# A change to a kernel

A Trainium2 kernel in raw Bass. Each change is traced through the code before it is run; then its result is given, and at the end why.

## The inputs

From the reference program:

~~~python
D_MODEL = 2048
BATCH = 1
SEQ = 256
DEPTH = 2
D_MIX = D_MODEL
HEAD_DIM = 128
N_HEADS_A = 8
N_HEADS_B = 8
D_A = N_HEADS_A * HEAD_DIM
D_B = N_HEADS_B * HEAD_DIM
IDX_HEADS = 16
IDX_DIM = 64
TOPK_MAX = 256
Q_BLOCK = 128
RET_CHUNK = 128
N_BUCKETS = 32
MAX_EXACT = 16
MAX_DISTANCE = 128
ROPE_BASE = 10000.0
EPS = 1e-6
IN_SIZES = (D_A, HEAD_DIM, HEAD_DIM, D_A, IDX_HEADS * IDX_DIM, IDX_DIM, IDX_HEADS, D_B, D_B, D_B, D_B)
N_IN = 2 * D_A + 2 * HEAD_DIM + IDX_HEADS * IDX_DIM + IDX_DIM + IDX_HEADS + 4 * D_B
DEPTH_2 = 1
PLE_DIM = 256
D_CONV = D_MODEL // 2
CONV_K = 3
D_REC = D_MODEL // 2
HG_HEAD_DIM = 128
HG_HEADS = D_REC // HG_HEAD_DIM
HG_VDIM = D_REC // HG_HEADS
CHUNK = 64
LB_FLOOR = 1e-30
IN_SPLITS = [D_CONV, D_CONV, D_CONV, D_CONV,
             D_REC, D_REC, D_REC, D_REC,
             D_MODEL, D_MODEL]
IN_COLS = sum(IN_SPLITS)
_drawn_inputs = setup_inputs
def setup_inputs(seed=0):
    out = dict(first_inputs(seed))
    for name, value in second_inputs(seed + 1).items():
        if name != "x":
            out[name + "_2"] = value
    return out
def setup_inputs(seed=0):
    import zlib
    import numpy as np
    out = dict(_drawn_inputs(seed))
    spreads = {}
    factors = {'q_norm_gain': 8.0,
     'k_norm_gain': 8.0,
     'ret_norm_gain': 4.968,
     'norm_mix_g_2': 4.236,
     'hg_norm_g_2': 64.0,
     'ple_norm_g_2': 64.0,
     'final_norm_g_2': 7.743,
     'p_2': 8.0,
     'w_ple_gate_2': 8.0,
     'w_ple_proj_2': 8.0}
    for name, (base, spread) in spreads.items():
        noise = np.random.default_rng([zlib.crc32(name.encode()), seed]).standard_normal(out[name].shape)
        drawn = base * np.exp(spread * noise) if base else spread * noise
        out[name] = __import__('jax').numpy.asarray(drawn.astype(out[name].dtype))
    for name, factor in factors.items():
        out[name] = (out[name] * factor).astype(out[name].dtype)
    return out
~~~

## The kernel

This version passes the check below. Parts that the changes do not touch are left out, as marked.

~~~python
from contextlib import ExitStack, contextmanager
import math
import numpy as np
import concourse.bass as bass
from concourse import mybir
F32 = mybir.dt.float32
F32R = mybir.dt.float32r
BF16 = mybir.dt.bfloat16
I32 = mybir.dt.int32
U8 = mybir.dt.uint8
ALU = mybir.AluOpType
ACT = mybir.ActivationFunctionType
AX = mybir.AxisListType.X
ds = bass.ds
P = 128
D = 2048
S = 256
M = S // P
KT = D // P
DEPTH = 2
HD = 128
NH = 8
# ... lines 23 to 45 left out
C_ID = 0
# ... lines 47 to 55 left out
V1 = {"b_mod": (0, 96), "norm_gain": (96, 32)}
V2, _at = {}, 0
for _n, _k in (("c", 16), ("norm_mix_g_2", 16), ("hg_norm_g_2", 8), ("ple_norm_g_2", 16), ("conv_w_2", 24),
               ("lb_param_2", 8), ("ret_norm_gain", 16), ("q_norm_gain", 2), ("k_norm_gain", 2)):
    V2[_n] = (_at, _k)
    _at += _k
NV2 = _at
LEVELS = 7
KPG = P // NB
# ... lines 65 to 76 stand in the diff
    k[:, C_ID:C_ID + P] = np.eye(P)
    r = np.arange(P)
    k[:, C_MASK:C_MASK + P] = (r[None, :] >= r[:, None])
    k[:, C_MASK + P:C_MASK + 2 * P] = 1.0
    half = HD // 2
    k[:, C_INV:C_INV + half] = np.float32(10000.0) ** (-np.arange(half, dtype=np.float32) / np.float32(half))
    lg = np.log1p(-np.exp2(-5.0 - np.arange(NH)))
    for m in range(M):
# ... lines 85 to 98 left out
class Seen:
    def __init__(self, eng, sem, start=0):
        self.eng, self.sem, self.n, self.i, self.per, self.base = eng, sem, start, None, 0, 0
    def next(self, more=1):
        self.n += more
        return self.n + self.base if self.i is None else self.i * self.per + (self.base + self.n)
    def skip(self, n):
        self.n += n
    def ahead(self, n):
        v = self.next(n)
        self.n -= n
        return v
# ... lines 111 to 121 left out
def build(nc, x, c, positions, rel_bias, norm_gain, w_mod, b_mod, w_in, q_norm_gain, k_norm_gain, ret_norm_gain,
# ... lines 123 to 125 left out
    with ctx:
        def sb(name, shape, dt=F32):
            return ctx.enter_context(nc.sbuf_tensor(name, shape, dt))
        def sem(name):
            return ctx.enter_context(nc.semaphore(name))
        xres = sb("xres", [P, M, D])
        ht_hi = sb("ht_hi", [P, KT, S], F32R)
        ht_lo = sb("ht_lo", [P, KT, S], F32R)
        proj = sb("proj", [P, M, 8192])
        raw = sb("raw", [P, RAW, 4, CH])
        w_hi = sb("w_hi", [P, SPL, 2, CH], F32R)
        w_lo = sb("w_lo", [P, SPL, 2, CH], F32R)
# ... lines 138 to 142 left out
        acol = sb("acol", [P, DEPTH * KT])
# ... lines 144 to 152 left out
        ident = kst[:, C_ID:C_ID + P]
# ... lines 154 to 157 left out
        macc = scr[:, 3072:5120].rearrange("p (b e n) -> p b e n", b=2, e=2)
        macc_h = proj[:, :, 6144:7168].rearrange("p e (b n) -> p b e n", b=2)
        xs = proj[:, :, 0:D]
# ... lines 161 to 174 left out
        def xt(k, n=1):
            return proj[:, k // 8, D + k % 8 * S:D + (k % 8 + n) * S]
# ... lines 177 to 180 left out
        def v2(n, i=0, k=1):
            return vcol[:, P + V2[n][0] + i:P + V2[n][0] + i + k]
# ... lines 183 to 210 left out
        def level_views(dst, src, levels_of=range(LEVELS)):
            for n in levels_of:
                h = 64 >> n
                dv, sv = (a.rearrange("p (n two t) -> p n two t", two=2, t=h) for a in (dst[:, n, :], src))
                yield (n, (dv[:, :, 0, :], sv[:, :, 0, :]), (dv[:, :, 1, :], sv[:, :, 1, :]),
                       sv[:, :, 0, h - 1:h].broadcast_to([P, S // (2 * h), h]))
        def of_layer(l):
            return lambda k: (one(acol, l * KT + k), one(modc, l * 48 + k))
        def of_outputs(l):
            return lambda k: None if k < NH else v2("ret_norm_gain", l * NH + k - NH)
        def gains(name):
            return lambda k: v2(name, k)
        acc = ctx.enter_context(nc.psum_tensor("acc", [P, 2, M, CH], F32))
        tps = ctx.enter_context(nc.psum_tensor("tps", [P, 2, CH], F32))
        sps = ctx.enter_context(nc.psum_tensor("sps", [P, 2, CH], F32))
        key_cols, bias_cols = sps[:, 0, :], sps[:, 1, :]
        gates = nc.dram_tensor("gates", (DEPTH * KT, P), F32, kind="Internal").ap()
        embedded = nc.dram_tensor("embedded", (S, D), F32, kind="Internal").ap()
        p_in = proj[:, :, 2304:2560]
        pt_hi, pt_lo = ht_hi[:, 4:6, :], ht_lo[:, 4:6, :]
# ... lines 231 to 242 left out
        raw_landed = [sem(f"raw_landed{j}") for j in range(RAW)]
        hi_ready = sem("hi_ready")
        raw_read = sem("raw_read")
        split_used = sem("split_used")
        acc_taken = sem("acc_taken")
# ... lines 248 to 252 left out
        mod_summed = sem("mod_summed")
# ... lines 254 to 258 left out
        gate_out = sem("gate_out")
        gate_bc = sem("gate_bc")
        s_levels = sem("s_levels")
        rb_zeroed = sem("rb_zeroed")
        buckets_ready = sem("buckets_ready")
        pick_ready = sem("pick_ready")
        xs_ready = sem("xs_ready")
        xt_turned = sem("xt_turned")
# ... lines 267 to 272 stand in the diff
        onehot_used = sem("onehot_used")
        bias_ready = sem("bias_ready")
        rot_ready = sem("rot_ready")
        sums_ready = sem("sums_ready")
        squares_ready = sem("squares_ready")
        row_summed = sem("row_summed")
        root_ready = sem("root_ready")
        rstd_ready = sem("rstd_ready")
        turn_in = sem("turn_in")
        turned = sem("turned")
        turn_hi = sem("turn_hi")
        turn_lo = sem("turn_lo")
# ... lines 285 to 379 left out
        def landed_start(t):
            return sum(32 if j % 10 < 8 else 16 for j in range(t % RAW, t + 1, RAW))
# ... lines 382 to 389 left out
        def slots_of_chunks():
            plan, item, piece = [{}, {}], 0, 4 * 8
            for l in range(DEPTH):
                for k in range(0 if l else 2, NCH + 5):
                    rows, mods = [], {}
                    for j in range(4):
                        rows.append(item % RAW)
                        item += 1
                        if 2 * j + 1 in PIECES[l].get(k, ()):
                            mods[2 * j + 1] = piece // 4, piece % 4, item % RAW
                            item, piece = item + 1, piece + 1
                    plan[l][k] = rows, mods
                assert item % RAW == 0 and piece % 4 == 0
            return plan
        PLAN = slots_of_chunks()
        SUM_AT, TAKE_AT = {}, {}
        for l in range(DEPTH):
            for k in range(0 if l else 2, NCH + 5):
                for x, (n, q, slot) in PLAN[l][k][1].items():
                    if q == 3:
                        SUM_AT[n], TAKE_AT[n] = (l, k, 7), (l, k + 1, 3)
                        if 8 <= k < 11:
                            at = k if x == 1 else k + 1
# ... lines 413 to 420 stand in the diff
        def home(n):
            if 12 <= n < 16 or n == 23:
                return macc_h[:, (n + n // 23) % 2, :, :]
            return macc[:, n % 2, :, :]
        block = ctx.enter_context(nc.Block())
        @block.sync
        def _(sp):
            free = Seen(sp, raw_read)
# ... lines 429 to 440 left out
            def pieces(src, col, n, width=CH, kts=4):
                for j in range(RAW):
                    sp.wait_ge(raw_read, free.next(2))
                    sp.dma_start(raw[:, j, 0:kts, 0:width], src(j, col, width)).then_inc(raw_landed[j], 16)
            def land(slot, src, width=CH):
                sp.wait_ge(raw_read, free.next(2))
                sp.dma_start(raw[:, slot, :, 0:width], src).then_inc(raw_landed[slot], 16)
            for i in range(4):
                for j in range(8):
                    slot = (10 * i + j) % RAW
                    sp.wait_ge(raw_read, free.next(2))
                    for b in range(2):
                        sp.dma_start(raw[:, slot, :, :].rearrange("p (k a) n -> p k a n", a=2)[:, :, b, :],
                                     wm[0][:, 2 * j:2 * j + 2, b * D + i * CH:b * D + (i + 1) * CH])\
                          .then_inc(raw_landed[slot], 16)
                for g in range(2):
                    land((10 * i + 8 + g) % RAW, full(wi[0])(i, CHUNKS[g] * CH, CH))
            for l in range(DEPTH):
                for k, g in enumerate(CHUNKS + [NCH] + [0, 1, 2, 3]):
# ... lines 460 to 463 left out
                    for j in range(4):
                        land(rows[j], w(j, g * CH, width), width)
                        if 2 * j + 1 in mods:
                            n, q, slot = mods[2 * j + 1]
                            land(slot, full(wm[n // 12])(q, n % 12 * CH, CH))
                if l == 0:
                    for j in range(RAW):
                        sp.wait_ge(raw_read, free.next(2))
                        sp.dma_start(raw[:, j, 0:2, :], wp2[:, :, j * CH:(j + 1) * CH]).then_inc(raw_landed[j], 16)
# ... lines 473 to 489 left out
        def _(pe):
            pe.sem_inc(split_used, SPL)
            pe.sem_inc(turned, 2)
            pe.sem_inc(mod_summed, 2)
            pe.sem_inc(qn_turned, 2)
            pe.sem_inc(hg_turned, 1)
            pe.sem_inc(cv_turned, 2)
            lo = Seen(pe, raw_read, 8)
            taken = Seen(pe, acc_taken)
            t_in, t_lo = Seen(pe, turn_in), Seen(pe, turn_lo)
            def layer_pair(p):
# ... lines 501 to 504 left out
                for e in range(2):
                    for m in range(M):
                        o, col = e * S + m * P, (2 * p + e) * P
                        tr = pe.transpose(tps[:, p % 2, o:o + P], xl[:, m, col:col + P], ident)
                    tr.then_inc(turned, 1)
            def layer_ready(x):
                if x < 6:
                    layer_pair(x + 2)
                if x < 8:
                    t_lo.skip(2)
                    pe.wait_ge(turn_lo, t_lo.ahead(2))
            def gemm(turns, halves, group, width=CH, side=None, side_per=None, at=None,
# ... lines 517 to 519 left out
                def last_by_rows(n):
                    buf = (n // group + base) % 2
                    for m in range(M):
                        for x, (slot, kts) in enumerate(halves[n:]):
                            if m == 0:
                                pe.wait_ge(raw_read, lo.next(reads))
                            for u, kt in enumerate(kts):
                                hi_m, lo_m = (a[:, kt, m * P:(m + 1) * P] for a in (ht_hi, ht_lo))
# ... lines 528 to 530 left out
                                mm = pe.matmul(o, lo_m, w_hi[:, slot, u, 0:width], start=False,
# ... lines 532 to 536 left out
                def body(t, first):
                    for x, (slot, kts) in enumerate(halves):
# ... lines 539 to 545 left out
                        if x % group == 0:
                            pe.wait_ge(acc_taken, taken.next())
                        pe.wait_ge(raw_read, lo.next(reads))
                        for u, kt in enumerate(kts):
                            for m in range(M):
                                hi_m, lo_m = (a[:, kt, m * P:(m + 1) * P] for a in (ht_hi, ht_lo))
# ... lines 552 to 555 left out
                                mm = pe.matmul(o, lo_m, w_hi[:, slot, u, 0:width], start=False, stop=stop)
                        mm.then_inc(split_used, 1)
                        if at:
# ... lines 559 to 561 left out
                            if (l, k, x % 8) in SUMS:
                                n = SUMS[l, k, x % 8]
                                if 8 <= k < 12:
                                    pe.wait_ge(qt_ready, qtr.ahead(2))
                                if k == 12:
                                    pe.wait_ge(rqt_ready, rq.ahead(2))
# ... lines 568 to 583 left out
            def early_pair(p, source, wait):
                if p == 0:
                    early[0] = t_lo.n
                wait(p)
                for e in range(2):
                    pe.wait_ge(turn_lo, t_lo.ahead(0))
                    for m in range(M):
                        o = e * S + m * P
                        tr = pe.transpose(tps[:, p % 2, o:o + P], source(2 * p + e, m), ident)
                tr.then_inc(turned, 2)
                t_lo.skip(2)
# ... lines 595 to 604 left out
            def early_ready(x):
                if x < 8:
                    pe.wait_ge(turn_lo, early[0] + 2 * x + 4)
# ... lines 608 to 611 left out
            pe.transpose(tps[:, 0, 0:P], vcol[:, 0:P], ident)
            pe.transpose(tps[:, 0, P:P + NV2], xn[0:NV2, 0, 0, :], ident[0:NV2, 0:NV2]).then_inc(vec_turned, 1)
            m_taken = Seen(pe, mod_taken)
            m_ready = Seen(pe, mod_ready)
            def mod_sums(src, parts=1):
# ... lines 617 to 619 left out
                for j in range(4):
                    for e in range(parts):
                        mm = pe.matmul(tps[:, 1, j:j + 1], src[:, e, j * P:(j + 1) * P], ones,
                                       start=e == 0, stop=e == parts - 1)
                mm.then_inc(mod_summed, 1)
            def spread_keys(n):
# ... lines 626 to 629 left out
                for e in range(CH // w):
                    at = P * (g0 + e)
                    mm = pe.matmul(key_cols[:, e * w:(e + 1) * w], key_pick[:, at:at + P], b_t, start=True, stop=True)
                mm.then_inc(keys_spread, 1)
            def look_up(n):
# ... lines 635 to 638 left out
                for e in range(CH // w):
                    for m in range(w // P):
                        c = (n % 4 * (CH // w) + e) * KPG * NH + m * S
                        mm = pe.matmul(bias_cols[:, c:c + KPG * NH], onehot[:, n % 2, e * w + m * P:e * w + (m + 1) * P],
                                       rb_diag, start=True, stop=True)
                mm.then_inc(onehot_used, 1)
# ... lines 645 to 648 left out
            def steps(n, count):
                for j in range(n, n + count):
                    if j < 23:
                        spread_keys(j + 1)
                    look_up(j)
            def pair_sums():
                pe.wait_ge(mod_taken, m_taken.next())
                m_taken.skip(1)
                pe.wait_ge(mod_ready, m_ready.next())
                for b in range(2):
                    for j in range(4):
# ... lines 660 to 705 stand in the diff
            qn, qtr, prb, ptr, yr = (Seen(pe, s) for s in (qn_ready, qt_ready, probs_ready, pt_ready, y_ready))
            rq, rs, rt = (Seen(pe, s) for s in (rqt_ready, rst_ready, ret_taken))
            rd = Seen(pe, rot_done, 2)
            kr, gt = Seen(pe, k_ready), Seen(pe, gate_rows)
            def index_queries(g):
                for b in range(2):
                    for m in range(M):
                        o = QI + (2 * g + b) * P
                        tr = pe.transpose(tps[:, 0, b * S + m * P:b * S + (m + 1) * P], proj[:, m, o:o + P], ident)
                tr.then_inc(qi_turned, 1)
# ... lines 716 to 722 left out
            def index_start(t, x, first):
                if x == 12:
                    pe.wait_ge(acc_taken, taken.ahead(1))
                    pe.wait_ge(k_ready, kr.next())
                    for m in range(M):
                        tr = pe.transpose(tps[:, 0, m * P:(m + 1) * P], xn[:, 0, m, :], ident)
                    tr.then_inc(k_turned, 1)
# ... lines 730 to 740 left out
            def gate_columns(l):
                pe.wait_ge(mod_taken, 1 + 12 * (l + 1))
                pe.transpose(tps[0:KT, 0, 0:P], modc[:, l * 48 + 32:l * 48 + 48], ident).then_inc(gate_turned, 1)
            def gate_and_keys(l, x):
                if x == 4 and l == 0:
                    gate_columns(l)
                if x == 10:
# ... lines 748 to 750 left out
                    for m in range(M):
                        tr = pe.transpose(tps[:, 0, S + m * P:S + (m + 1) * P], xn[:, 1, m, :], ident)
                    tr.then_inc(k_turned, 1)
            def heads(t, x, first):
                if first and x == 0:
                    pe.wait_ge(kt_ready, ktt.next())
                    pe.wait_ge(mod_taken, m_taken.ahead(1))
                if x % 8 == 5:
                    pe.wait_ge(mod_taken, m_taken.ahead(1))
# ... lines 760 to 763 left out
                for b in range(2):
                    if x % 8 == 0:
                        pe.wait_ge(qn_ready, qn.next())
                        for m in range(M):
                            tr = pe.transpose(tps[:, b, m * P:(m + 1) * P], xn[:, b, m, :], ident)
                        tr.then_inc(qn_turned, 1)
# ... lines 770 to 775 left out
                    if x % 8 == 5:
                        pe.wait_ge(probs_ready, prb.next())
                        for n in range(3):
                            tr = pe.transpose(tps[:, b, n * P:(n + 1) * P], lg[:, b, n * P:(n + 1) * P], ident)
                        tr.then_inc(probs_turned, 1)
# ... lines 781 to 787 left out
            def retention(l, u):
                p, n = u // 4, u % 4
                if 4 <= u <= 16 and n == 0:
                    for b in range(2):
                        h = 2 * (p - 1) + b
                        pe.wait_ge(rst_ready, rs.next())
                        pe.wait_ge(acc_taken, 2 + LAYER * l + (12 if p <= 2 else 13))
# ... lines 795 to 799 left out
                if u < 16 and n == 0:
                    pe.wait_ge(mod_taken, m_taken.ahead(1))
                for b in range(2):
                    h = 2 * p + b
                    if u < 16 and n == 0:
                        pe.wait_ge(rot_done, rd.next())
                        for w, col in enumerate((QB, KB)):
                            for m in range(M):
                                tr = pe.transpose(tps[:, b, w * S + m * P:w * S + (m + 1) * P],
                                                  proj[:, m, col + h * HD:col + (h + 1) * HD], ident)
                        tr.then_inc(rqk_turned, 1)
                    if u < 16 and n == 2:
                        if p == 0:
                            pe.wait_ge(y_ready, yr.ahead(2))
# ... lines 814 to 834 left out
            def embedding_turned(t, x, first):
                if x == 11:
                    pe.wait_ge(p_landed, 16)
                    for k in range(2):
                        for m in range(M):
                            o = k * S + m * P
                            tr = pe.transpose(tps[:, 0, o:o + P], p_in[:, m, k * P:(k + 1) * P], ident)
# ... lines 842 to 899 left out
            def hgrn(t, x, first):
                g, n, c = 2 * t + x // 8, x % 8, x // 8
                begin = first and x < 8
                if n == 1:
                    pe.wait_ge(hg_in, hin.next())
                    for b in range(2):
                        for m in range(M):
                            tr = pe.transpose(tps[:, 0, b * S + m * P:b * S + (m + 1) * P], xn[:, b, m, :], ident)
# ... lines 908 to 919 left out
            def conv_turn(b, u=True, gate=True):
                pe.wait_ge(cv_in, cin.next())
                pe.wait_ge(cv_y, cy.next())
                for m in range(M):
                    if u:
                        tr = pe.transpose(tps[:, b, m * P:(m + 1) * P], xn[:, b, m, :], ident)
                    if gate:
                        tr = pe.transpose(tps[:, b, S + m * P:S + (m + 1) * P], lgc[:, b, m, :], ident)
# ... lines 928 to 931 left out
            def conv_second(t, x, first):
                if x in (2, 3, 5, 6):
                    conv_turn((2, 3, 5, 6).index(x) % 2, gate=False)
                if 10 <= x < 14:
                    if x == 10:
                        pe.wait_ge(hg_y, 1 + NH)
                    for b in range(2):
# ... lines 939 to 941 left out
                        for m in range(M):
                            tr = pe.transpose(tps[:, b, m * P:(m + 1) * P], proj[:, m, col:col + P], ident)
# ... lines 944 to 979 left out
        def _(act):
# ... lines 981 to 991 left out
            slot_free = Seen(act, split_used)
# ... lines 993 to 999 left out
            def split(turns, nh, group, width=CH, halves=2, evac=None, side=None, side_per=None, at=None,
# ... lines 1001 to 1007 left out
                def body(t, first):
                    for x in range(nh):
# ... lines 1010 to 1027 left out
                        if first and prior and x == 3:
                            last, n = prior
                            act.wait_ge(split_used, results.next(8))
# ... lines 1031 to 1043 left out
            def turn_tile(k, scale):
                act.wait_ge(turned, t_out.next())
                act.activation(ht_hi[:, k, :], tps[:, k % 2, 0:S], ACT.Copy, scale=scale).then_inc(turn_hi, 1)
            def layer_pair(p, scales):
# ... lines 1048 to 1050 left out
                else:
                    act.wait_ge(turned, t_out.next(2))
                    if p >= 2:
                        act.wait_ge(turn_lo, 2 + 2 * KT + 2 * (p - 1))
# ... lines 1055 to 1060 left out
                act.activation(ht_hi[:, 2 * p:2 * p + 2, :], h32[:, p % 2, :, :], ACT.Copy).then_inc(turn_hi, 2)
            def early_pair(p, gain=None):
                act.wait_ge(turned, t_out.next(2))
                for e in range(2):
                    k = 2 * p + e
                    act.activation(ht_hi[:, k, :], tps[:, p % 2, e * S:(e + 1) * S], ACT.Copy,
                                   **({"scale": gain(k)} if gain and gain(k) is not None else {})).then_inc(turn_hi, 1)
# ... lines 1068 to 1082 left out
            def row_root():
                act.wait_ge(row_summed, rsum.next())
                act.activation(st[:, 2:4], st[:, 0:2], ACT.Sqrt, bias=eps, scale=1.0 / D).then_inc(root_ready, 1)
            act.wait_ge(vec_turned, 1)
            link(act.activation(vcol[:, :], tps[:, 0, 0:P + NV2], ACT.Copy))
            act.activation(v2("c", 0, KT), v2("c", 0, KT), ACT.Silu).then_inc(vec_ready, 1)
# ... lines 1089 to 1094 left out
            def bias_out(j):
# ... lines 1096 to 1102 left out
                if j < 4:
                    for m in range(M):
                        r = act.activation(o[:, m, :, :], i[:, m, :, :], ACT.Copy)
                else:
                    r = act.activation(o, i, ACT.Copy)
                r.then_inc(bias_ready, 1)
            def steps(n, count):
                for j in range(n, n + count):
                    o = onehot[:, j % 2, :]
                    act.wait_ge(keys_spread, j + 1)
                    if j >= 2:
                        act.wait_ge(onehot_used, j - 1)
                    act.activation(o, key_cols, ACT.Abs, bias=kst[:, C_NB:C_NB + 1]).then_inc(spread_read, 1)
                    act.wait_ge(spread_read, j + 1)
                    act.activation(o, o, ACT.Relu, bias=ones, scale=-1.0).then_inc(onehot_ready, 1)
                    if j % 4 == 0 and j:
                        bias_out(j // 4 - 1)
            def turned_rows(k):
                act.wait_ge(xt_turned, k // 2 + 1)
                act.activation(xt(k, 2), tps[:, 0, :], ACT.Copy).then_inc(xt_ready, 1)
            def scaled_rows(i):
                if i == 0:
                    act.wait_ge(rstd_ready, 1)
                for m in range(M):
                    act.activation(xs[:, m, i * CH:(i + 1) * CH], xres[:, m, i * CH:(i + 1) * CH], ACT.Copy,
                                   scale=st[:, 22 + m:23 + m]).then_inc(xs_ready, 1)
            def formed_tiles(i):
                act.wait_ge(columns_ready, i + 1)
                for k in (4 * i, 4 * i + 2):
                    for e in range(2):
                        scale, bias_col = of_layer(0)(k + e)
                        act.activation(xt(k + e), xt(k + e), ACT.Identity, scale=scale, bias=bias_col).then_inc(tiles_formed, 1)
# ... lines 1135 to 1164 stand in the diff
            rr, ktn, qtn, dr = (Seen(act, s) for s in (sums_ready, k_turned, qi_turned, dots_ready))
            qnt, mx, pbt = Seen(act, qn_turned, 2), Seen(act, max_ready), Seen(act, probs_turned)
            rqt_t, rout, rvar = Seen(act, rqk_turned), Seen(act, ret_out), Seen(act, ret_var)
            from_embedding = [0, 0]
            def embedding_tiles(t, x, first):
                if x == 15:
                    act.wait_ge(p_turned, 1)
                    act.activation(pt_hi, tps[:, 0, :].rearrange("p (k t) -> p k t", t=S), ACT.Copy).then_inc(p_hi, 1)
            def embedding_out(t, x, first):
                if first and x in (0, 1):
                    for c in (2 * x, 2 * x + 1):
                        if c == 0:
                            act.wait_ge(rstd_ready, 4)
                        act.activation(xl[:, 0, c * CH:(c + 1) * CH], xres[:, 0, c * CH:(c + 1) * CH], ACT.Copy,
                                       scale=st[:, 22:23]).then_inc(rows_scaled[0], 1)
                if first and x in (-1, 0, 1, 4):
                    g = (-1, 0, 1, 4).index(x)
                    act.wait_ge(split_used, from_embedding[0] + g + 1)
                    act.activation(emb[:, :, g * CH:(g + 1) * CH], acc[:, (from_embedding[1] + g) % 2, :, :], ACT.Copy)\
                       .then_inc(acc_taken, 1)
            gtu, grd, gout = Seen(act, gate_turned), Seen(act, gate_rows), Seen(act, gate_out)
            def scaled_by_row(o, b, func):
                for m in range(M):
                    r = act.activation(o[:, m, :], acc[:, b, m, :], func, scale=st[:, 22 + m:23 + m])
                r.then_inc(acc_taken, 1)
            def row_steps(x, wait, count):
# ... lines 1191 to 1194 left out
                if x == 10:
                    row_root()
                    act.wait_ge(rstd_ready, count)
            def to_proj(width=CH, func=ACT.Copy, base=0, step=CH, rows=False):
                def evac(g, b):
                    if rows:
                        return scaled_by_row(proj[:, :, ds(base + g * step, width)], b, func)
                    act.activation(proj[:, :, ds(base + g * step, width)], acc[:, b, :, 0:width], func)\
                       .then_inc(acc_taken, 1)
                return evac
            for l in range(DEPTH):
                first_acc = 2 + LAYER * l
                def index_keys(t, x, first):
                    if l and x == 4:
                        act.wait_ge(acc_taken, first_acc)
# ... lines 1210 to 1214 left out
                    if x == 15:
                        act.wait_ge(k_turned, ktn.next())
                        act.activation(kit, tps[:, 0, 0:S], ACT.Copy).then_inc(kt_ready, 1)
# ... lines 1218 to 1221 left out
                def index_queries():
                    act.wait_ge(qi_turned, qtn.next())
                    act.activation(qt, tps[:, 0, :].rearrange("p (b t) -> p b t", b=2), ACT.Copy).then_inc(qit_ready, 1)
# ... lines 1225 to 1229 left out
                def gate_columns():
                    act.wait_ge(gate_turned, gtu.next())
                    act.activation(ttmp[0:KT, P:2 * P], tps[0:KT, 0, 0:P], ACT.Copy).then_inc(gate_rows, 1)
                def gates_out(l):
                    act.wait_ge(gate_rows, grd.next())
                    act.dma_start(gates[l * KT:(l + 1) * KT, :], ttmp[0:KT, P:2 * P]).then_inc(gate_out, 16)
                def norms(t, x, first):
# ... lines 1237 to 1246 left out
                    if x == 9:
                        if l == 0:
                            gates_out(l)
                        act.wait_ge(acc_taken, first_acc + 5)
                        act.activation(proj[:, :, GA:GA + DA], proj[:, :, GA:GA + DA], ACT.Silu).then_inc(ga_ready, 1)
                    if x == 14:
                        act.wait_ge(k_turned, ktn.next())
                        act.activation(ktile, tps[:, 0, S:2 * S], ACT.Copy, scale=v2("k_norm_gain", l)).then_inc(kt_ready, 1)
                def probs_columns():
                    for b in range(2):
                        act.wait_ge(probs_turned, pbt.next())
                        act.activation(pt[:, b, :], tps[:, b, 0:384], ACT.Copy).then_inc(pt_ready, 1)
# ... lines 1259 to 1492 left out
        def _(dve):
# ... lines 1494 to 1505 left out
            hi = Seen(dve, hi_ready)
            results = Seen(dve, split_used, SPL)
            groups = [0]
            t_hi, t_lo = Seen(dve, turn_hi), Seen(dve, turn_lo)
            def split(turns, nh, group, width=CH, halves=2, evac=None, side=None, side_per=None, at=None,
# ... lines 1511 to 1517 left out
                def body(t, first):
                    for x in range(nh):
# ... lines 1520 to 1536 left out
                        if at and x % 8 in mods:
                            n, q, slot = mods[x % 8]
# ... lines 1539 to 1567 left out
            def layer_pair(p, scales):
# ... lines 1569 to 1579 left out
                dve.tensor_tensor(ht_lo[:, 2 * p:2 * p + 2, :], h32[:, p % 2, :, :], ht_hi[:, 2 * p:2 * p + 2, :].bitcast(F32),
                                  ALU.subtract).then_inc(turn_lo, 2)
            def early_pair(p, gain=None):
                dve.wait_ge(turn_hi, t_hi.next(2))
                for e in range(2):
                    k = 2 * p + e
                    src, h, o = tps[:, p % 2, e * S:(e + 1) * S], ht_hi[:, k, :].bitcast(F32), ht_lo[:, k, :]
# ... lines 1587 to 1591 left out
                    r.then_inc(turn_lo, 1)
# ... lines 1593 to 1617 left out
            lp = v2("lb_param_2", 0, NH)
            dve.tensor_tensor(lb_t[:, 0, :], lp, lp, ALU.subtract).then_inc(lb_stats, 1)
            m_free, m_sum = Seen(dve, mod_summed), Seen(dve, mod_summed, 2)
            m_land = [Seen(dve, s) for s in raw_landed]
            own = Seen(dve, raw_read, 8)
            def mod_piece(to, q, slot, one_sum=False):
                if q == 0:
                    dve.wait_ge(mod_summed, m_free.next())
                dve.wait_ge(raw_landed[slot], m_land[slot].next(16))
                for u in range(2):
                    if q or u:
                        dve.wait_ge(raw_read, own.ahead(0))
                    for e in range(2):
                        kt = 4 * q + 2 * u + e
                        if q == 0 and u == 0:
                            r = dve.tensor_scalar(to[:, e, :], raw[:, slot, 2 * u + e, :], v2("c", kt), None, ALU.mult)
                        else:
                            r = dve.scalar_tensor_tensor(to[:, e, :], raw[:, slot, 2 * u + e, :], v2("c", kt),
                                                         to[:, e, :], ALU.mult, ALU.add)
                    r.then_inc(raw_read, 1)
                    own.skip(1)
                if q == 3 and one_sum:
                    dve.wait_ge(raw_read, own.ahead(0))
                    dve.tensor_tensor(to[:, 0, :], to[:, 0, :], to[:, 1, :], ALU.add).then_inc(mod_ready, 1)
            def mod_take(cm):
                dve.wait_ge(mod_summed, m_sum.next())
                dve.tensor_tensor(modc[:, ds(cm * 4, 4)], tps[:, 1, 0:4], vcol[:, ds(V1["b_mod"][0] + cm * 4, 4)],
                                  ALU.add).then_inc(mod_taken, 1)
            root, accs = Seen(dve, root_ready), Seen(dve, acc_taken, 2)
            sqr = Seen(dve, squares_ready)
            def row_sum():
                dve.wait_ge(squares_ready, sqr.next(8))
                dve.tensor_reduce(st[:, 0:2], st[:, 56:64].rearrange("p (m g) -> p m g", m=M), AX, ALU.add)\
# ... lines 1651 to 1662 left out
            def angles():
# ... lines 1664 to 1667 left out
                link(dve.tensor_scalar(ang_n, ang, 1.0 / (2 * math.pi), big, ALU.mult, ALU.add))
                link(dve.tensor_scalar(ang_n, ang_n, -big, None, ALU.add))
# ... lines 1670 to 1673 left out
                for cc in (c1, c2, c3):
                    link(dve.scalar_tensor_tensor(ang, ang_n, -cc, ang, ALU.mult, ALU.add))
# ... lines 1676 to 1678 left out
            def lower_bound():
# ... lines 1680 to 1682 left out
                link(dve.tensor_tensor(lb_t[:, 1, :], lb_t[:, 0, :], lb_t[:, 0, :], ALU.subtract))
                link(dve.tensor_scalar(lb_t[:, 1, :], lb_t[:, 1, :], 0.0, 1.0 - 1e-6, ALU.max, ALU.min))
                dve.tensor_scalar(lbc[:, 0:NH], lb_t[:, 1, :], -1.0, 1.0, ALU.mult, ALU.add)
                link(dve.tensor_scalar(lbc[:, NH:2 * NH], lb_t[:, 1, :], 1e-30, None, ALU.max))
            modc_pairs, b_pairs = (a[:, o:o + 2 * KT].rearrange("p (a k) -> p a k", a=2) for a, o in
                                   ((modc, 0), (vcol, V1["b_mod"][0])))
            def columns(i):
                at = slice(4 * i, 4 * i + 4)
                dve.wait_ge(mod_summed, m_sum.next(2))
                dve.tensor_tensor(modc_pairs[:, :, at], tps[:, 1, 0:8].rearrange("p (a k) -> p a k", a=2), b_pairs[:, :, at],
                                  ALU.add).then_inc(mod_taken, 2)
# ... lines 1694 to 1714 stand in the diff
                        row_inverse()
# ... lines 1716 to 1735 stand in the diff
            du, rsr, rtk, rrt = Seen(dve, dots_used, 1), Seen(dve, rs_ready), Seen(dve, ret_taken, 2), Seen(dve, ret_root)
            gar, mbr = Seen(dve, ga_ready), Seen(dve, idx_causal)
            mbd = Seen(dve, mb_ready)
            mtk = Seen(dve, mod_taken, 1)
            mtk.skip(8)
            def gains_of_layer(l):
                dve.wait_ge(mod_taken, mtk.next(12))
                dve.scalar_tensor_tensor(acol[:, l * KT:(l + 1) * KT], modc[:, l * 48 + KT:l * 48 + 2 * KT], 1.0,
                                         v1("norm_gain", l * KT, KT), ALU.add, ALU.mult).then_inc(scale_ready, 1)
# ... lines 1745 to 1757 left out
            for l in range(DEPTH):
# ... lines 1759 to 1763 left out
                def index_sum(k):
                    for e in range(2):
                        dve.wait_ge(relu_ready, rl.next())
                        dve.wait_ge(dots_used, du.next())
                        for m in range(M):
                            o = slice(0, P) if m == 0 else slice(P, 384)
                            w = WI + 2 * k + e
                            r = dve.scalar_tensor_tensor(idx[:, o], sps[:, e, o], proj[:, m, w:w + 1], idx[:, o],
                                                         ALU.mult, ALU.add)
                        r.then_inc(dots_used, 1)
                def index(t, x, first):
                    if x == 4:
                        dve.wait_ge(acc_taken, accs.next(3))
                    if x >= 4 and x % 2 == 0:
                        index_sum(x // 2 - 2)
                def squares(a, z):
                    for m in range(M):
# ... lines 1781 to 1783 left out
                        r = dve.tensor_reduce(st[:, 4 + 9 * m + a:4 + 9 * m + z], w.rearrange("p (h d) -> p h d", d=HD),
                                              AX, ALU.add)
# ... lines 1786 to 1793 left out
                def norms_and_selection(t, x, first):
                    if x == 0 or x == 2:
                        index_sum(6 + x // 2)
                    if x == 2:
                        dve.wait_ge(dots_used, du.ahead(1))
                        dve.sem_inc(idx_ready, 1)
                    if x == 4:
                        dve.wait_ge(acc_taken, accs.next(3))
# ... lines 1802 to 1814 left out
                    if x == 13:
                        dve.wait_ge(acc_taken, accs.next())
# ... lines 1817 to 1954 left out
            def hgrn_merge():
                dve.wait_ge(hg_a, har.next())
                for r in range(5):
                    dve.sem_inc(dve_passed, 1)
                    src = (sps[:, r // 2, r % 2 * S:(r % 2 + 1) * S] if r < 4 else tps[:, 1, 0:S])\
# ... lines 1960 to 2086 left out
            def add_x(g, b):
                xs = xres[:, :, ds(g * CH, CH)]
# ... lines 2089 to 2094 left out
            def weighted(g):
                dve.wait_ge(acc_taken, accs.next())
                e, xs = (a[:, :, g * CH:(g + 1) * CH] for a in (emb_in, xres))
# ... lines 2098 to 2125 left out
        def _(pool):
# ... lines 2127 to 2151 left out
            xs = Seen(pool, acc_taken, 2)
# ... lines 2153 to 2281 left out
~~~

## The check

Each version is built for the chip and then run in the instruction-level simulator with its race detector on. The run must end, and the outputs must be finite and agree with the reference within bounds. A version can fail by a data race, a semaphore race, a deadlock, NaN or inf, wrong values, a read of memory that it has not written, or a refusal by the build. The simulator fills memory that was never written with NaN and refuses most reads of bytes that still belong to an earlier tile.

## Change 1, to the kernel above

~~~diff
--- before.py
+++ after.py
@@ -65,12 +65,12 @@
 CHUNKS = [6, 5, 4, 3, 2, 1, 0, 7, 8, 9, 10, 11, 12, 13]
 FULL = (1, 3, 5, 7)
 PIECES = [{2: FULL, 3: FULL, 4: FULL, 5: FULL, 6: (1, 3), 8: (1, 3, 7), 9: FULL, 10: FULL, 11: (1, 3, 5),
-           12: (7,), 13: (3, 7), 14: (7,), 15: (1, 3), 16: FULL, 17: FULL, 18: (1, 3)},
+           12: (7,), 13: (1, 3, 7), 15: (1, 3), 16: FULL, 17: FULL, 18: (1, 3)},
           {1: (3, 7), 2: (1, 3, 7), 3: (1, 3, 7), 4: (1, 5), 5: (1, 5), 6: (1, 3), 8: (1, 3)}]
 RAW = 4
 SPL = 4
 TURNS = {p + 1: p for p in range(8)}
-STEPS = [(6, 1, 4), (1, 1, 4), (1, 1, 4), (1, 0, 0)]
+STEPS = [(7, 6), (0, 6), (0, 5), (0, 0)]
 LAYER = NCH + 1 + 4 + 4
 def constants():
     k = np.zeros((P, C_N), np.float32)
@@ -267,6 +267,7 @@
         xt_ready = sem("xt_ready")
         columns_ready = sem("columns_ready")
         tiles_formed = sem("tiles_formed")
+        early_read = sem("early_read")
         keys_spread = sem("keys_spread")
         spread_read = sem("spread_read")
         onehot_ready = sem("onehot_ready")
@@ -413,8 +414,8 @@
                             SUM_AT[n], TAKE_AT[n] = (l, at, 1), (l, at, 5)
                         if k == 11:
                             SUM_AT[n], TAKE_AT[n] = (l, k + 1, 2), (l, k + 1, 6)
-                        if k == 14:
-                            SUM_AT[n], TAKE_AT[n] = (l, k + 1, 7), (l, k + 2, 3)
+                        if k == 13:
+                            SUM_AT[n], TAKE_AT[n] = (l, k + 2, 7), (l, k + 3, 3)
                         if k == 18:
                             SUM_AT[n], TAKE_AT[n] = (l, k, 5), None
         SUMS, TAKES = ({v: n for n, v in d.items() if v} for d in (SUM_AT, TAKE_AT))
@@ -660,46 +661,55 @@
                         mm = pe.matmul(tps[:, 1, 4 * b + j:4 * b + j + 1], macc[:, b, 0, j * P:(j + 1) * P], ones,
                                        start=True, stop=True)
                 mm.then_inc(mod_summed, 2)
-            n = 0
-            for i, (a, c, d) in enumerate(STEPS):
-                if i == 0:
-                    steps(0, a)
-                for k in (4 * i, 4 * i + 2):
-                    pe.wait_ge(xs_ready, M * (i + 1))
-                    if k:
-                        pe.wait_ge(xt_ready, k // 2)
-                    for e in range(2):
-                        for m in range(M):
-                            o = e * S + m * P
-                            tr = pe.transpose(tps[:, 0, o:o + P], xs[:, m, (k + e) * P:(k + e + 1) * P], ident)
-                    tr.then_inc(xt_turned, 1)
+            def turn_rows(k):
+                pe.wait_ge(xs_ready, M * (k // 4 + 1))
+                if k:
+                    pe.wait_ge(xt_ready, k // 2)
+                for e in range(2):
+                    for m in range(M):
+                        o = e * S + m * P
+                        tr = pe.transpose(tps[:, 0, o:o + P], xs[:, m, (k + e) * P:(k + e + 1) * P], ident)
+                tr.then_inc(xt_turned, 1)
+            def quarter_half(i, g, h):
+                if g == 0:
+                    t_lo.skip(2)
+                    pe.wait_ge(turn_lo, t_lo.ahead(2))
+                pe.wait_ge(raw_read, 8 + 20 * i + 16 + 2 * g + h + 1)
+                for u in range(2):
+                    kt = 4 * i + 2 * h + u
+                    for m in range(M):
+                        hi_m, lo_m = (t[:, kt, m * P:(m + 1) * P] for t in (ht_hi, ht_lo))
+                        o = acc[:, g, m, :]
+                        pe.matmul(o, hi_m, w_hi[:, 2 * g + h, u, :], start=kt == 0, stop=False)
+                        pe.matmul(o, hi_m, w_lo[:, 2 * g + h, u, :], start=False, stop=False)
+                        mm = pe.matmul(o, lo_m, w_hi[:, 2 * g + h, u, :], start=False, stop=kt == KT - 1)
+                mm.then_inc(split_used, 1)
+            pe.wait_ge(acc_taken, taken.next(2))
+            steps(0, 6)
+            turn_rows(0)
+            turn_rows(2)
+            n = 6
+            for i, (a, d) in enumerate(STEPS):
+                pair_sums()
                 if i:
-                    steps(n, a)
-                pair_sums()
-                steps(n + a, c)
-                n += a + c
-                lo.skip(16)
-                for g in range(2):
-                    if i == 0:
-                        pe.wait_ge(acc_taken, taken.next())
-                    for h in range(2):
-                        if g == 0:
-                            t_lo.skip(2)
-                            pe.wait_ge(turn_lo, t_lo.ahead(2))
-                        pe.wait_ge(raw_read, lo.next())
-                        slot = 2 * g + h
-                        for u in range(2):
-                            kt = 4 * i + 2 * h + u
-                            for m in range(M):
-                                hi_m, lo_m = (t[:, kt, m * P:(m + 1) * P] for t in (ht_hi, ht_lo))
-                                o = acc[:, g, m, :]
-                                pe.matmul(o, hi_m, w_hi[:, slot, u, :], start=kt == 0, stop=False)
-                                pe.matmul(o, hi_m, w_lo[:, slot, u, :], start=False, stop=False)
-                                mm = pe.matmul(o, lo_m, w_hi[:, slot, u, :], start=False, stop=kt == KT - 1)
-                        mm.then_inc(split_used, 1)
-                        if d:
-                            steps(n, 1)
-                            n += 1
+                    quarter_half(i - 1, 1, 1)
+                else:
+                    steps(6, 1)
+                    n = 7
+                quarter_half(i, 0, 0)
+                if i < 3:
+                    turn_rows(4 * i + 4)
+                    steps(n, 1)
+                quarter_half(i, 0, 1)
+                if i < 3:
+                    turn_rows(4 * i + 6)
+                    steps(n + 1, 1)
+                quarter_half(i, 1, 0)
+                if i < 3:
+                    steps(n + 2, d - 2)
+                n += d
+            quarter_half(3, 1, 1)
+            lo.skip(80)
             pe.wait_ge(bias_ready, 6)
             ktt, dots = Seen(pe, kt_ready), Seen(pe, dots_used, 0)
             qit = Seen(pe, qit_ready)
@@ -1135,30 +1145,33 @@
                     act.wait_ge(tiles_formed, k + 2)
                     act.activation(ht_hi[:, k:k + 2, :], xt(k, 2).rearrange("p (e t) -> p e t", e=2), ACT.Copy)\
                        .then_inc(turn_hi, 2)
-            n = 0
-            for i, (a, c, d) in enumerate(STEPS):
+            def quarter_rounded(i, g, h):
+                t = 10 * i + 8 + g
+                if h == 0:
+                    act.wait_ge(raw_landed[t % RAW], landed_start(t))
+                act.wait_ge(split_used, slot_free.next())
+                act.activation(w_hi[:, 2 * g + h, :, :], raw[:, t % RAW, 2 * h:2 * h + 2, :], ACT.Copy).then_inc(hi_ready, 1)
+            steps(0, 3)
+            row_root()
+            steps(3, 3)
+            scaled_rows(0)
+            turned_rows(0)
+            turned_rows(2)
+            n = 7
+            for i, (a, d) in enumerate(STEPS):
+                for g, h in ((0, 0), (0, 1), (1, 0)):
+                    quarter_rounded(i, g, h)
                 if i == 0:
-                    steps(0, a)
-                    row_root()
-                    scaled_rows(0)
-                for k in (4 * i, 4 * i + 2):
-                    turned_rows(k)
-                if i:
-                    steps(n, a)
-                for g in range(2):
-                    t = 10 * i + 8 + g
-                    for h in range(2):
-                        if h == 0:
-                            act.wait_ge(raw_landed[t % RAW], landed_start(t))
-                        act.wait_ge(split_used, slot_free.next())
-                        act.activation(w_hi[:, 2 * g + h, :, :], raw[:, t % RAW, 2 * h:2 * h + 2, :], ACT.Copy)\
-                           .then_inc(hi_ready, 1)
-                steps(n + a, c)
+                    steps(6, 1)
                 formed_tiles(i)
+                quarter_rounded(i, 1, 1)
                 if i < 3:
                     scaled_rows(i + 1)
-                steps(n + a + c, d)
-                n += a + c + d
+                    turned_rows(4 * i + 4)
+                    steps(n, 1)
+                    turned_rows(4 * i + 6)
+                    steps(n + 1, d - 1)
+                n += d
             bias_out(5)
             results.skip(8)
             groups[0] += 2
@@ -1694,21 +1707,37 @@
                 dve.wait_ge(mod_taken, 1 + 2 * (i + 1))
                 dve.scalar_tensor_tensor(acol[:, at], modc[:, KT + 4 * i:KT + 4 * i + 4], 1.0,
                                          v1("norm_gain", 4 * i, 4), ALU.add, ALU.mult).then_inc(columns_ready, 1)
+            def modulate(i, j):
+                slot = (10 * i + j) % RAW
+                dve.wait_ge(raw_landed[slot], m_land[slot].next(32))
+                for u in range(2):
+                    kt, src, to = 2 * j + u, raw[:, slot, 2 * u:2 * u + 2, :], macc[:, :, u, :]
+                    if j == 0:
+                        dve.tensor_scalar(to, src, v2("c", kt), None, ALU.mult).then_inc(early_read, 1)
+                    else:
+                        dve.wait_ge(raw_read, own.ahead(-1))
+                        dve.scalar_tensor_tensor(to, src, v2("c", kt), to, ALU.mult, ALU.add).then_inc(raw_read, 1)
+                        own.skip(1)
+            def first_read(i):
+                dve.wait_ge(early_read, 2 * i + 2)
+                dve.sem_inc(raw_read, 2)
+                own.skip(2)
+            def quarter_low(i, g, h):
+                dve.wait_ge(hi_ready, hi.next())
+                dve.tensor_tensor(w_lo[:, 2 * g + h, :, :], raw[:, (10 * i + 8 + g) % RAW, 2 * h:2 * h + 2, :],
+                                  w_hi[:, 2 * g + h, :, :].bitcast(F32), ALU.subtract).then_inc(raw_read, 1)
+                own.skip(1)
+            def tiles_low(k):
+                dve.wait_ge(turn_hi, t_hi.next(2))
+                t_lo.skip(2)
+                dve.tensor_tensor(ht_lo[:, k:k + 2, :], xt(k, 2).rearrange("p (e t) -> p e t", e=2),
+                                  ht_hi[:, k:k + 2, :].bitcast(F32), ALU.subtract).then_inc(turn_lo, 2)
+            m_free.skip(8)
+            modulate(0, 0)
             for i in range(4):
-                dve.wait_ge(mod_summed, m_free.next(2))
-                for j in range(8):
-                    slot = (10 * i + j) % RAW
-                    dve.wait_ge(raw_landed[slot], m_land[slot].next(32))
-                    for u in range(2):
-                        kt, src = 2 * j + u, raw[:, slot, 2 * u:2 * u + 2, :]
-                        if j == 0:
-                            r = dve.tensor_scalar(macc[:, :, u, :], src, v2("c", kt), None, ALU.mult)
-                        else:
-                            dve.wait_ge(raw_read, own.ahead(-1))
-                            r = dve.scalar_tensor_tensor(macc[:, :, u, :], src, v2("c", kt), macc[:, :, u, :],
-                                                         ALU.mult, ALU.add)
-                        r.then_inc(raw_read, 1)
-                        own.skip(1)
+                first_read(i)
+                for j in range(1, 8):
+                    modulate(i, j)
                     if i == 0 and j == 3:
                         row_sum()
                     if i == 0 and j == 5:
@@ -1716,20 +1745,15 @@
                 dve.wait_ge(raw_read, own.ahead(0))
                 dve.tensor_tensor(macc[:, :, 0, :], macc[:, :, 0, :], macc[:, :, 1, :], ALU.add).then_inc(mod_ready, 1)
                 for g in range(2):
-                    t = (10 * i + 8 + g) % RAW
-                    m_land[t].skip(16)
-                    for h in range(2):
-                        if g and h:
-                            columns(i)
-                        dve.wait_ge(hi_ready, hi.next())
-                        dve.tensor_tensor(w_lo[:, 2 * g + h, :, :], raw[:, t, 2 * h:2 * h + 2, :],
-                                          w_hi[:, 2 * g + h, :, :].bitcast(F32), ALU.subtract).then_inc(raw_read, 1)
-                        own.skip(1)
-                for k in (4 * i, 4 * i + 2):
-                    dve.wait_ge(turn_hi, t_hi.next(2))
-                    t_lo.skip(2)
-                    dve.tensor_tensor(ht_lo[:, k:k + 2, :], xt(k, 2).rearrange("p (e t) -> p e t", e=2),
-                                      ht_hi[:, k:k + 2, :].bitcast(F32), ALU.subtract).then_inc(turn_lo, 2)
+                    m_land[(10 * i + 8 + g) % RAW].skip(16)
+                for g, h in ((0, 0), (0, 1), (1, 0)):
+                    quarter_low(i, g, h)
+                columns(i)
+                if i < 3:
+                    modulate(i + 1, 0)
+                tiles_low(4 * i)
+                tiles_low(4 * i + 2)
+                quarter_low(i, 1, 1)
             results.skip(16)
             groups[0] += 2
             rl, sc, lbr, prb, ho = (Seen(dve, s) for s in (relu_ready, scores_ready, lb_ready, probs_ready, heads_out))
~~~

### Trace

1. The diff, in order.
- `PIECES`: layer 0 chunk 13 becomes (1, 3, 7) and chunk 14 goes. `STEPS` becomes pairs.
- New semaphore `early_read`.
- `SUM_AT`/`TAKE_AT`: the test on k moves from 14 to 13, offsets +2/+3.
- PE: new `turn_rows` (tps bank 0) and `quarter_half` (acc, w_hi, w_lo, explicit `raw_read` values). `quarter_half(i, 1, 1)` moves behind `pair_sums` of trip i+1.
- ACT: `quarter_rounded`. Slot 3 is rounded after `formed_tiles`, and the row work moves ahead.
- DVE: `modulate`, `first_read`, `quarter_low`, `tiles_low`. The `mod_summed` wait becomes `m_free.skip(8)`. `modulate(i + 1, 0)` is issued before `quarter_low(i, 1, 1)`, and its `raw_read` credit is given later by `sem_inc`.

2. Pieces. The count starts at 32. Layer 0 chunks 2 to 5 add 16, chunk 6 adds 2, chunk 8 adds 3, chunks 9 and 10 add 8, chunk 11 adds 3, chunk 12 adds 1: 33 pieces done. Chunk 13 now adds three, so its last piece has offset 35, absolute 67, with q = 3 and n = 16. Formerly that piece was at chunk 14. The sum is at (0, 13+2, 7), formerly 14+1 = 15, and the take at chunk 16, x = 3, both unchanged. The item total of the layer is unchanged, so the assertion holds.

3. Steps. PE runs 0 to 5, then 6, then 7, 8 and 9–12 in trip 0 (n = 13), 13–18 in trip 1 (n = 19), 19–23 in trip 2 (n = 24), and none in trip 3. ACT runs 3+3, then 6, then `steps(7,1)`, `steps(8,5)`, and the same totals afterwards. Both reach 24.

4. Can PE and ACT block each other? In trip 0 PE look-up 6 needs ACT step 6, which stands behind three roundings. Their slots are free from the initial `pe.sem_inc(split_used, SPL)`. `turn_rows(4)` needs `scaled_rows(1)`, which stands behind `quarter_rounded(0, 1, 1)`, also initially free. In trip 1 slot 3 needs the release by `quarter_half(0, 1, 1)`, which PE issues right after `pair_sums` of trip 1. That pair needs DVE's modulates, of which j = 1 to 7 follow `quarter_low(0, 1, 1)`, for which ACT has `formed_tiles(0)` beforehand. No cycle appears.

5. macc reuse. Does `modulate(i + 1, 0)` overwrite macc while `pair_sums` reads it? `columns(i)` runs first and does `dve.wait_ge(mod_summed, m_sum.next(2))`: 4, 6, 8, 10, with 2 preset. That wait follows the pair's completion, so the dropped `m_free` wait is covered.

6. tps bank 0 and xt. `turn_rows(k)` waits `xt_ready` >= k//2, and ACT's `turned_rows(k)` waits `xt_turned` >= k//2+1. For k = 4 these are 2 and 3. One tile pair at a time is in the bank; the sums use bank 1.

7. `raw_read` accounting. `own` starts at 8 and each trip adds 20: 2 from `first_read`, 14 from j = 1..7, 4 from `quarter_low`. PE's constant `8 + 20*i + 16 + 2*g + h + 1` agrees: quarter (1,1) of trip 0 is 28. SP's item t waits 2t+2, assuming `free` reaches the loop at 0, as the preset 8 and four slots imply. Item 13 therefore waits 28 and refills slot 13 % 4 = 1, which held item 9, the g = 1 weights of trip 0.

8. Who brings `raw_read` from 27 to 28? The intended increment is that of `quarter_low(0, 1, 1)`, on the completion of its subtract, which reads raw slot 1. The instructions that follow on DVE are those of `first_read(1)`:
`dve.wait_ge(early_read, 2 * i + 2)` with value 4, then `dve.sem_inc(raw_read, 2)`.
`early_read` reaches 4 when both operations of `modulate(1, 0)` complete. They were issued before both `tiles_low` calls and before `quarter_low(0, 1, 1)`. So the wait says nothing of that subtract and is normally already met.

9. Does `sem_inc` itself follow the subtract's completion? The Trainium skill's PSUM page states that semaphore operations run on the sequencer, which waits only for earlier engine instructions to be dispatched, so a trailing increment is no completion signal. The code itself agrees: `first_read` waits on DVE's own `early_read` before the increment, and `norms_and_selection` waits on `dots_used` before `dve.sem_inc(idx_ready, 1)`. Hence `raw_read` can go 27 to 29 with the subtract in flight.

10. Which waits are exposed?
- PE's wait for 28 in `quarter_half(0, 1, 1)` comes after `pair_sums` of trip 1. Its `mod_ready` wait follows a DVE operation preceded by `dve.wait_ge(raw_read, own.ahead(0))`, which needs every `raw_read` increment issued so far and thus the subtract's too. PE is closed. For the last trip there is no later `first_read`.
- SP's wait for 28 has no such second condition in `land` or the modulation loop. In that loop `sp.wait_ge(raw_read, free.next(2))` is followed at once by `sp.dma_start(raw[:, slot, ...])`. At 29 it passes and item 13 is written into slot 1 while the subtract may still read `raw[:, 1, 2:4, :]`.

11. Could another condition hold SP back? Item 12 waits 26, reached with `quarter_low(0, 0, 1)`, so SP is likely parked exactly at 28. Item 13 (j = 3 of trip 1) is consumed only later and cannot provide an order. The same occurs at 48 and 68 for trips 1 and 2. The first trip is safe, since `first_read(0)` follows `modulate(0, 0)` alone.

12. DVE's own waits. `modulate(1, 1)` with u = 0 waits own−1 = 29, reachable by 27 + 2 without the subtract. The data it needs, macc from `modulate(1, 0)`, is covered by `early_read`, so this instance does no damage.

13. Weighing. Slots, steps, piece numbers, macc and tps reuse, and the PE waits close. The fault met first is the sequencer increment in `first_read(i)` for i >= 1: it is not ordered after the engine increment of `quarter_low(i-1, 1, 1)`, and SP's wait for 28 can be met by either. This is a semaphore race; the slot overwrite that would follow is a data race behind it. The forecast is a semaphore race, with some doubt about how the simulator orders a sequencer increment behind the same engine's work.

Verdict before the run: it fails with a semaphore race (chance of passing: 33 in 100).

### Result

The version failed with a semaphore race.

~~~text
SemaphoreRace: SP (I-103) waits for semaphore $113 raw_read >= 28, which can be met by DVE (I-12583) (incremented it to 27), DVE (I-12596) (incremented it to 28) and also by DVE (I-12583) (incremented it to 27), DVE (I-12598) (incremented it to 30): on hardware the wait may pass after either.
~~~

## Trying a fix

Steps 8 to 10 found this: DVE I-12583 and I-12596 bring raw_read to 27 and 28, while I-12598, the unordered `sem_inc` of `first_read(1)`, can release SP I-103 first. That increment must follow all earlier DVE credits, which `own.ahead(0)` counts.

~~~diff
--- before.py
+++ after.py
@@ -1721,4 +1721,5 @@
             def first_read(i):
                 dve.wait_ge(early_read, 2 * i + 2)
+                dve.wait_ge(raw_read, own.ahead(0))
                 dve.sem_inc(raw_read, 2)
                 own.skip(2)
~~~

In `first_read(i)` the added wait is for 8 + 20*i: 8, 28, 48, 68. From trip 1 on, the last credit in it is the preceding `quarter_low(i-1, 1, 1)`, so 28 and its later forms have one source. The subtract is already issued and needs nothing behind this wait, so no cycle appears. The likely preset of 8 covers trip 0. The remaining risk is a hidden second race around the moved pieces or the reordered steps; passing is more likely. Chance of passing: 84 in 100.

The patched version passed the check.

The run confirms that no race, deadlock or wrong value remains in the simulator; a chip was not tried. The patch cures the fault: the slot's refill now follows the subtract. It also holds `modulate(i + 1, 1)` until that subtract has completed. No other printed place needs mending. The preset of 8 on `raw_read` was a guess at left-out lines.

## Why change 1 failed

The message reports the two increments as unordered, and the rule behind it is on the Trainium skill's PSUM page: a standalone semaphore operation runs on the sequencer, which waits only for earlier engine instructions to be dispatched. Before the change the two credits of j = 0 were attached to `dve.tensor_scalar` itself, and it was issued behind all four subtracts of the trip before.

A chip is exposed too: SP's item 13 may be written into raw slot 1 while the subtract still reads it. Whether a DMA would land early enough is not run.

The trace in hindsight. The trace's forecast of a semaphore race was right. Step 8 decided it, with step 9 supplying the sequencer rule and step 10 the exposed SP wait; these three hold.

Step 7 rested on a guess that `free` reaches the loop at 0, since lines after its creation are left out; the reported wait for 28 fits it. The result settles the doubt in step 13: the checker does treat the `sem_inc` as unordered with the subtract. The alternative meetings of 48 and 68 in step 11, and the overwrite, were not shown by a run. The patched version's added wait also covers the weaker DVE wait of step 12.

To carry over. Where a standalone increment shares a semaphore with the completion increments of engine instructions, check each wait that does not count it. Where it could otherwise meet the wait in place of a counted one, the increment must be ordered after that wait, or after all the increments that the wait counts, including those of work moved in between.
